# A change to a kernel

A Trainium2 kernel in Tile. Each change is traced through the code before it is run; then its result is given, and at the end why.

## The inputs

From the reference program:

~~~python
D_MODEL = 1024
BATCH = 1
SEQ = 512
DEPTH = 1
GRID_W = 64
D_MIX = 256
N_BRANCH = 4
EPS = 1e-6
HY_ORDER = 2
HY_SHORT = 3
HY_BANDS = 16
HY_EMB = 2 * HY_BANDS + 1
HY_FFN = 64
HY_TARGET = 1e-2
HY_FAST_DECAY = 0.3
HY_SLOW_DECAY = 1.5
FN_GROUPS = 4
MLA_HEADS = 4
MLA_NOPE = 64
MLA_ROPE = 32
MLA_V = 64
MLA_Q_RANK = 256
MLA_KV_RANK = 128
ROPE_THETA = 10000.0
Q_BLOCK = 128
NA_HEADS = 4
NA_HEAD_DIM = D_MIX // NA_HEADS
NA_WIN_R = 8
NA_WIN_C = 16
N_EXPERTS = 16
EC_CAPACITY_FACTOR = 2
D_FF_EXPERT = 1024
PLE_DIM = 256
HY_COLS = 3 * D_MIX
FN_COLS = D_MIX
NA_COLS = 3 * D_MIX
GATE_COLS = N_BRANCH * D_MODEL
IN_SIZES = (HY_COLS, FN_COLS, MLA_Q_RANK, MLA_KV_RANK, MLA_ROPE, NA_COLS, GATE_COLS)
IN_COLS = sum(IN_SIZES)
kernel_name = "hybrid_hyena_fnet_mla_natten_ec_moe_encoder"
~~~

The reference program's inputs, by name, type and shape:

~~~text
x: float32 [1, 512, 1024]
p: float32 [1, 1, 512, 256]
norm1_g: float32 [1, 1024]
w_in: float32 [1, 1024, 6304]
b_gate: float32 [1, 4096]
hy_conv_w: float32 [1, 3, 768]
hy_conv_b: float32 [1, 768]
hf_w1: float32 [1, 33, 64]
hf_b1: float32 [1, 64]
hf_freq: float32 [1, 2, 64]
hf_w2: float32 [1, 64, 64]
hf_b2: float32 [1, 64]
hf_w3: float32 [1, 64, 1024]
hy_skip: float32 [1, 2, 256]
q_norm_g: float32 [1, 256]
w_uq: float32 [1, 256, 384]
kv_norm_g: float32 [1, 128]
w_ukv: float32 [1, 128, 512]
rpb: float32 [1, 4, 15, 31]
w_br: float32 [1, 4, 256, 1024]
w_out: float32 [1, 1024, 1024]
norm2_g: float32 [1, 1024]
w_router: float32 [1, 1024, 16]
w_e_gate: float32 [1, 16, 1024, 1024]
w_e_up: float32 [1, 16, 1024, 1024]
w_e_down: float32 [1, 16, 1024, 1024]
norm3_g: float32 [1, 1024]
w_ple_gate: float32 [1, 1024, 1024]
w_ple_proj: float32 [1, 256, 1024]
final_g: float32 [1024]
~~~

## The kernel

This version passes the check below. Parts that the changes do not touch are left out, as marked.

~~~python
import math
from contextlib import ExitStack, contextmanager, nullcontext
import numpy as np
import concourse.bass as bass
from concourse import mybir
F32 = mybir.dt.float32
F32R = mybir.dt.float32r
I32 = mybir.dt.int32
U32 = mybir.dt.uint32
AF = mybir.ActivationFunctionType
ALU = mybir.AluOpType
AX = mybir.AxisListType
PSUM = bass.MemoryType.PSUM
DRAM = bass.MemoryType.DRAM
D = 1024
T = 512
R, C = 8, 64
EPS = 1e-6
NEG = -1.0e30
TWO_PI_1 = 6.28125
TWO_PI_2 = float(np.float32(2 * math.pi - 6.28125))
TWO_PI_3 = float(np.float32(2 * math.pi - 6.28125 - float(np.float32(2 * math.pi - 6.28125))))
MAGIC = 12582912.0
PI_CLAMP = 3.1415925
TP = np.arange(T)
NAT = (TP % R) * C + TP // R
PAR = np.array([r * C + 2 * c2 + par for par in range(2) for c2 in range(32) for r in range(8)])
BIG = 14
HEAP = 26
MB = 11
NP = 14
LP = 100
FN = (2, 4)
XW = (1, 5, 7)
PW = (3,)
KS = 4
WARM = 4
SOLO = (14, 15)
AGAIN = {(1, 0): "y", (2, 3): "y", (2, 4): "m", (2, 5): "m"}
N_ALL = 14 * 12 - 9
TAIL = (5, 6, 7, 8, 9, 10, 11, 12) + (0, 1, 2, 3) + (13, 4, 5, 6) + (7,) + (8, 9, 10, 11, 12, 13, 4, 5) + (6, 8, 9, 10) + (11,)
HOLD = 4
SOON = 3
FAR = 4096.0
SM = {}
def _smalls_layout():
    off = 0
    for name, n in (("g1", 8), ("bg", 32), ("cw0", 6), ("cw1", 6), ("cw2", 6), ("cb", 6), ("sk", 4), ("qg", 2),
                    ("kg", 1), ("g3", 8), ("g2", 8), ("fr0", 1), ("fr1", 1), ("fb1", 1), ("fb2", 1)):
        SM[name] = (off, n)
        off += n
    return off
NSM = _smalls_layout()
def shape_constants():
    f = np.arange(256)
    c = {}
    tok = PAR.reshape(4, 128)
    ang = 2 * np.pi * (f[None, None, :] + 0.5) * tok[:, :, None] / 1024.0
    c["c_ht"] = np.concatenate([np.cos(ang), np.sin(ang)], axis=2)
    fi = f.reshape(2, 128)
    ai = 2 * np.pi * (fi[:, :, None] + 0.5) * PAR[None, None, :] / 1024.0
    c["c_hi"] = np.stack([np.cos(ai), np.sin(ai)], axis=2) / 512.0
    fo = np.array([r * C + cc for cc in range(C) for r in range(4)])
    af = 2 * np.pi * ((fo[None, None, :] * tok[:, :, None]) % 512) / 512.0
    c["c_ft"] = np.concatenate([np.cos(af), np.sin(af)], axis=2)
    a64 = 2 * np.pi * np.outer(np.arange(64), np.arange(64)) / 64.0
    sc = 1.0 / math.sqrt(512 * 64)
    cc64 = np.zeros((128, 256))
    for g in range(2):
        s = slice(64 * g, 64 * g + 64)
        cc64[s, 64 * g:64 * g + 64] = np.cos(a64) * sc
        cc64[s, 128 + 64 * g:128 + 64 * g + 64] = -np.sin(a64) * sc
    c["c_c64"] = cc64
    f32 = np.float32
    inv = (f32(10000.0) ** (-np.arange(0, 32, 2, dtype=f32) / f32(32))).astype(f32)
    ra = (np.arange(T, dtype=f32)[:, None] * inv).astype(f32)[NAT].T.astype(np.float64)
    co = np.concatenate([np.cos(ra), np.cos(ra)])
    si = np.concatenate([-np.sin(ra), np.sin(ra)])
    c["c_rope"] = np.stack([np.tile(co, (4, 1)), np.tile(si, (4, 1))], axis=1)
    t01 = np.linspace(0.0, 1.0, T, dtype=f32)
    bands = np.linspace(1e-4, 15, 16, dtype=f32)
    za = ((f32(2.0 * math.pi) * np.arange(T, dtype=f32))[:, None] * bands).astype(f32) / f32(T)
    z = np.concatenate([t01[:, None], np.cos(za.astype(np.float64)), -np.sin(za.astype(np.float64))], axis=1)
    c["c_z"] = z[PAR].T
    mx, mn = math.log(1e-2) / 0.3, math.log(1e-2) / 1.5
    dl = np.abs(np.linspace(mn, mx, 256, dtype=f32))
    win = np.exp(-(t01[:, None] * dl).astype(np.float64))
    wb = win.copy()
    wb[0] = 0.0
    c["c_win"] = np.stack([win, wb], axis=1)[PAR].reshape(4, 128, 512).transpose(1, 0, 2)
    q = np.arange(128)
    cl, rq = q // 8, q % 8
    masks = []
    for typ, c0, k0, nk in ((0, 0, 0, 24), (1, 16, 8, 32), (2, 48, 40, 24)):
        cq = c0 + cl
        cs = np.clip(cq - 8, 0, 48)
        ck = k0 + np.arange(nk)
        ok = (ck[None, :] >= cs[:, None]) & (ck[None, :] < cs[:, None] + 16)
        masks.append(np.repeat(np.where(ok, 0.0, NEG), 8, axis=1))
    c["c_mask"] = np.concatenate(masks, axis=1)
    c["c_id"] = np.eye(128)
    c["c_rev"] = np.kron(np.eye(2), np.eye(64)[::-1])
    c["c_nat"] = np.tile(NAT[None, :], (128, 1))
    return {k: np.ascontiguousarray(v, dtype=np.float32) for k, v in c.items()}
def layouts(inp):
    a = {k: np.asarray(v) for k, v in inp.items()}
    x = a["x"][0]
    o = {"x": x}
    o["xT"] = x[NAT].T.reshape(8, 128, T).transpose(1, 0, 2)
    w = a["w_in"][0]
    cols = list(range(0, 768)) + list(range(768, 1024)) + list(range(1024, 1280)) + list(range(1280, 1408))
    pe = np.arange(1408, 1440)
    sw = np.concatenate([pe[16:], pe[:16]])
    cols += list(pe) + list(sw) + list(pe) + list(sw)
    cols += list(range(1440, 2208)) + list(range(2208, 6304))
    wt = w[:, cols].reshape(8, 128, 50, 128).transpose(2, 1, 0, 3).reshape(50, 128, 1024)
    o["w_in"] = wt
    o["w_br"] = a["w_br"][0].reshape(4, 2, 128, 8, 128).transpose(0, 3, 2, 1, 4).reshape(32, 128, 256)
    wuq = a["w_uq"][0].reshape(256, 4, 96)
    nope = wuq[:, :, :64].reshape(256, 256)
    pe = wuq[:, :, 64:]
    pes = np.concatenate([pe[:, :, 16:], pe[:, :, :16]], axis=2)
    wq = np.concatenate([nope, pe.reshape(256, 128), pes.reshape(256, 128)], axis=1)
    o["w_uq"] = wq.reshape(2, 128, 512).transpose(1, 0, 2)
    wkv = a["w_ukv"][0].reshape(128, 4, 128)
    o["w_ukv"] = np.concatenate([wkv[:, :, :64].reshape(128, 256), wkv[:, :, 64:].reshape(128, 256)], axis=1)
    rp = a["rpb"][0]
    pad = np.zeros((4, 15 * 31 + 128), np.float32)
    pad[:, 64:64 + 465] = rp.reshape(4, 465)
    q = np.arange(128)
    cl, rq = q // 8, q % 8
    m, rk = np.arange(32), np.arange(8)
    idx = 64 + (rk[None, None, :] - rq[:, None, None] + 7) * 31 + (m[None, :, None] + 7 - cl[:, None, None])
    o["rpb"] = pad[:, idx].transpose(1, 0, 2, 3).reshape(128, 4, 256)
    o["w_out"] = a["w_out"][0].reshape(4, 2, 128, 2, 512).transpose(3, 0, 2, 1, 4).reshape(8, 128, 1024)
    sm = np.zeros((128, NSM), np.float32)
    def put(name, v):
        off, n = SM[name]
        v = np.asarray(v).reshape(n, -1).T
        sm[:v.shape[0], off:off + n] = v
    put("g1", a["norm1_g"][0])
# ... lines 142 to 162 left out
    gate, up = (a[k][0].reshape(16, 8, 128, 1024) for k in ("w_e_gate", "w_e_up"))
    o["w_gu"] = np.concatenate([gate, up], axis=3)
    o["w_dn"] = a["w_e_down"][0].reshape(16, 4, 2, 128, 1024).transpose(0, 1, 3, 2, 4).reshape(16, 4, 128, 2048)
    o["w_ple_gate"] = a["w_ple_gate"][0].reshape(8, 128, 1024)
# ... lines 167 to 171 left out
def in_order(tc, nc, mark, engine):
    last, on = None, False
    for i in list(nc.cur_bb.bb.instructions):
        if on and i.engine == engine:
            if last is not None:
                tc.add_manual_dep(i, last.name, mybir.DependencyInfo(
                    mybir.DependencyClass.NoSync, mybir.DependencyReason.DATA), reason="in order")
            last = i
        on = on or i is mark
def body(tc, nc, A, out):
    with ExitStack() as ctx:
        _body(ctx, tc, nc, A, out)
def _body(ctx, tc, nc, A, out):
    act, dve, pool, pe, sp = nc.scalar, nc.vector, nc.gpsimd, nc.tensor, nc.sync
    p0 = ctx.enter_context(tc.tile_pool(name="p0", bufs=1))
    dram = ctx.enter_context(tc.tile_pool(name="dram", bufs=1, space=DRAM))
    psum = ctx.enter_context(tc.tile_pool(name="psum", bufs=1, space=PSUM))
    NBANK = {"mm": 2, "pj": 1, "y": 1, "b": 2, "t": 2}
    def ps(tag):
        return psum.tile([128, 512], F32, name=f"ps_{tag}", tag=tag, bufs=NBANK[tag])
    sm = p0.tile([128, NSM], F32, name="sm")
    act.dma_start(sm, A["sm"])
    ident = p0.tile([128, 128], F32, name="ident")
    ones = p0.tile([128, 1], F32, name="ones")
    dve.memset(ones, 1.0)
    rfil = p0.tile([128, 4], F32, name="rfil")
    tiny = ctx.enter_context(tc.tile_pool(name="tiny", bufs=1))
    rbs = p0.tile([128, 512], F32, name="rbs")
    def S(name, i=0):
        o, n = SM[name]
        return sm[:, o + i:o + i + 1]
# ... lines 203 to 207 left out
    hbg = p0.tile([128, 32], F32, name="hbg")
    dve.tensor_scalar(hbg, sm[:, SM["bg"][0]:SM["bg"][0] + 32], 0.5, None, op0=ALU.mult)
    def small(n, tag, dt=F32, bufs=8):
        return tiny.tile([128, 16], dt, name=tag, tag=tag, bufs=bufs)[:, :n]
    def rows(ap, b):
        return bass.AP(tensor=ap.tensor, offset=ap.offset + b * 16 * D, ap=[[D, 16], [C * D, 8], [1, D]])
    def rstd(v, scale, out=None, tag="r", part=None):
        n = v.shape[1]
        ve = small(n, tag + "v", bufs=2)
        if part is None:
            dve.tensor_scalar(ve, v, scale, EPS, op0=ALU.mult, op1=ALU.add)
        else:
            dve.scalar_tensor_tensor(ve, v, scale, part, op0=ALU.mult, op1=ALU.add)
        i = small(n, tag + "i", I32, bufs=2)
# ... lines 222 to 227 left out
        for it in range(3):
            if n == 1:
                dve.scalar_tensor_tensor(t, y, ve, y, op0=ALU.mult, op1=ALU.mult)
            else:
                dve.tensor_mul(t, y, y)
                dve.scalar_tensor_tensor(t, t, -0.5, ve, op0=ALU.mult, op1=ALU.mult)
            y2 = y if it < 2 else out if out is not None else small(n, tag + "o", bufs=2)
            dve.scalar_tensor_tensor(y2, t, 1.5, y, op0=ALU.add, op1=ALU.mult)
            y = y2
        return y
    def row_bcast(r, tag="b"):
        p = ps(tag)
        for b in range(4):
            pe.matmul(p[:, b * 128:(b + 1) * 128], r[:, b:b + 1].to_broadcast([128, 128]), ident,
                      start=True, stop=True)
        return p
    ring = ctx.enter_context(tc.tile_pool(name="ring", bufs=3))
    mpool = ctx.enter_context(tc.tile_pool(name="mp", bufs=1))
    def MT(name, dt=F32):
        return mpool.tile([128, 512], dt, name=name, tag="m", bufs=MB)
    def YT(name, dt=F32R):
        return mpool.tile([128, 512], dt, name=name, tag="y", bufs=8)
    ctxL = ctx.enter_context(ExitStack())
    ctxR = ctx.enter_context(ExitStack())
    hpool = ctxL.enter_context(tc.tile_pool(name="hT", bufs=1))
    wsp = ctxL.enter_context(tc.tile_pool(name="wsplit", bufs=2))
    gp = ctxL.enter_context(tc.tile_pool(name="gp", bufs=1))
    rb = ctxL.enter_context(tc.tile_pool(name="rb", bufs=4))
    ctxB = ctxR.enter_context(ExitStack())
    pin = ctxB.enter_context(tc.tile_pool(name="pin", bufs=8, side="right"))
    heap = ctxB.enter_context(tc.tile_pool(name="heap", bufs=HEAP, side="right"))
    def H(name, dt=F32):
        return heap.tile([128, 512], dt, name=name, tag="h")
    def PIN(name):
        return pin.tile([128, 512], F32, name=name, tag="p")
    def U_():
        return gp.tile([128, 528], F32, name="U", tag="U", bufs=2)
    wq = {}
    spare = []
    def room():
        if not spare:
            t = ring.tile([128, 2048], F32, name="w", tag="w")
            spare.extend([t[:, 0:1024], t[:, 1024:2048]])
        return spare.pop(0)
    def wload(key, src):
        t = room()
        sp.dma_start(t, src)
        wq[key] = t
    def wsplit(key):
        raw = wq.pop(key)
        hi = wsp.tile([128, 1024], F32R, name="whi", tag="whi")
        act.copy(hi, raw)
        lo = wsp.tile([128, 1024], F32R, name="wlo", tag="wlo")
        (pool if key in PW else dve).tensor_sub(lo, raw, hi.bitcast(F32))
        return hi, lo
    def split(name, v, alloc=H, eng=dve):
        n, w = v.shape
        hi = (YT if name == "ht" else alloc)(name + "h", F32R)[0:n, 0:w]
        lo = (YT if name == "P" else MT if name == "M" else alloc)(name + "l", F32R)[0:n, 0:w]
        act.copy(hi, v)
        eng.tensor_sub(lo, v, hi.bitcast(F32))
        return hi, lo
    def mms(p, w, ws, m, ms, start, stop):
        mm3(p, w[0][:, ws], w[1][:, ws], m[0][:, ms], m[1][:, ms], start, stop)
# ... lines 292 to 297 left out
    hhi = [hpool.tile([128, 512], F32R, name=f"hhi{k}") for k in range(8)]
    hlo = [hpool.tile([128, 512], F32R, name=f"hlo{k}") for k in range(8)]
    xt_ = []
    for k in range(8):
        t = PIN("xk")
        sp.dma_start(t, A["xT"][:, k])
        if k in XW:
            wload(XW.index(k), A["w_in"][XW.index(k)])
# ... lines 306 to 315 left out
    for k in range(8):
        s2 = H("sq")
        act.activation(s2, xt_[k], AF.Square)
        if sq is None:
            sq = s2
        else:
            dve.tensor_add(sq, sq, s2)
    w3 = [H("w3a"), H("w3b")]
    for o in range(2):
        sp.dma_start(w3[o][0:64], A["hf_w3"][:, o * 512:(o + 1) * 512])
    win = []
    for i in range(4):
        t = YT("win", F32)
        sp.dma_start(t, A["c_win"][:, i])
        win.append(t)
    ht = []
    for i in range(4):
        t = H("ht")
        sp.dma_start(t, A["c_ht"][i])
        ht.append(t)
    for m in range(3, 6):
# ... lines 337 to 341 left out
    def sin_layer(p, fr, fb):
        a = H("sa")[0:64]
        dve.tensor_scalar(a, p, S(fb)[0:64], S(fr)[0:64], op0=ALU.add, op1=ALU.mult)
        k = H("sk")[0:64]
        dve.tensor_scalar(k, a, 1.0 / (2 * math.pi), MAGIC, op0=ALU.mult, op1=ALU.add)
        dve.tensor_scalar(k, k, MAGIC, None, op0=ALU.subtract)
        for c in (TWO_PI_1, TWO_PI_2, TWO_PI_3):
            dve.scalar_tensor_tensor(a, k, -c, a, op0=ALU.mult, op1=ALU.add)
        dve.tensor_scalar(a, a, PI_CLAMP, -PI_CLAMP, op0=ALU.min, op1=ALU.max)
        act.activation(a, a, AF.Sin)
        return a
    def mm3(p, whi, wlo, mhi, mlo, start, stop):
        pe.matmul(p, whi, mhi, start=start, stop=False)
        pe.matmul(p, whi, mlo, start=False, stop=False)
        pe.matmul(p, wlo, mhi, start=False, stop=stop)
    def proj(whi, wlo, tag="mm"):
        p = ps(tag)
        for k in range(8):
            s = slice(k * 128, (k + 1) * 128)
            mm3(p, whi[:, s], wlo[:, s], hhi[k], hlo[k], k == 0, k == 7)
        return p
    def proj_in(m, dst, view=None):
        p = proj(*(w01[m] if m < 3 else wsplit(m)), "pj" if m == 2 else "mm")
        if view is None:
            dve.tensor_mul(dst, p, rbs)
        else:
            dve.tensor_mul(view(dst), p.rearrange("p (c a r) -> p a c r", a=2, r=8),
                           rbs.rearrange("p (c a r) -> p a c r", a=2, r=8))
    UC = []
    for m in range(6):
        U = U_()
# ... lines 373 to 391 left out
        if m == FN[1]:
            p = ps("b")
            pe.matmul(p[0:64], w1[0:64, 64:128], h1, start=True, stop=True)
            h2 = split("h2", sin_layer(p[0:64], "fr1", "fb2"))
            w3 = [split("w3", w3[o][0:64]) for o in range(2)]
    ht = [split("ht", t) for t in ht]
    Pt, Mt = [], []
    prs = ps("t")
    for i in range(4):
        fb = []
        for o in range(2):
            p = ps("b")
            mms(p, h2, slice(i * 128, (i + 1) * 128), w3[o], slice(0, 512), True, True)
            f = H("fb")
            dve.tensor_mul(f, p, win[i])
            fb.append(f)
        P_, M_, Q_ = H("P"), H("M"), H("Q")
# ... lines 409 to 422 left out
    KR, KI = [], []
# ... lines 424 to 440 left out
    for fc in range(2):
        r = []
        for tab in range(2):
            t = H("hi")
            sp.dma_start(t, A["c_hi"][fc, :, tab])
            r.append(t)
        hi_t.append(r)
# ... lines 448 to 506 left out
    Y = {}
    @contextmanager
    def later(n):
        c = tc.cur_priority
        tc.cur_priority = c + n
        yield
        if n:
            tc.cur_priority = c
    def put_y(n, c, t):
        hi = YT("yh")
        act.copy(hi, t)
        lo = YT("yl")
        dve.tensor_sub(lo, t, hi.bitcast(F32))
        Y[n, c] = hi, lo
# ... lines 521 to 534 left out
    M = [MT(f"M{d}") for d in range(8)]
    first = [True] * 8
    def gates(n):
        wbr = []
        for d in range(8):
            wload(("g", n, d), A["w_in"][18 + n * 8 + d])
            t = rb.tile([128, 256], F32, name="wb", tag="wb")
            sp.dma_start(t, A["w_br"][n * 8 + d])
            wbr.append(t)
        for d in range(8):
            bh = rb.tile([128, 256], F32R, name="bh", tag="bh", bufs=2)
            act.copy(bh, wbr[d])
            bl = rb.tile([128, 256], F32R, name="bl", tag="bl", bufs=2)
            dve.tensor_sub(bl, wbr[d], bh.bitcast(F32))
            p = proj(*wsplit(("g", n, d)))
            g = gp.tile([128, 512], F32, name="sg", tag="sg", bufs=3)
# ... lines 551 to 556 left out
            if first[d]:
                dve.scalar_tensor_tensor(M[d], g, 1.0, q, op0=ALU.add, op1=ALU.mult)
                first[d] = False
            else:
                dve.scalar_tensor_tensor(g, g, 1.0, q, op0=ALU.add, op1=ALU.mult)
                dve.tensor_add(M[d], M[d], g)
# ... lines 563 to 565 left out
    for i in range(2):
        sp.dma_start(rpb[i].rearrange("p (h m) -> p h m", h=2), A["rpb"][:, 2 * i:2 * i + 2])
    mk = [H("mk0"), H("mk1")]
    sp.dma_start(mk[0][:, 0:448], A["c_mask"][:, 0:448])
    sp.dma_start(mk[1][:, 0:192], A["c_mask"][:, 448:640])
    BM = {}
    for typ, (m0, nk, mt, mo) in enumerate(((64, 192, 0, 0), (0, 256, 0, 192), (0, 192, 1, 0))):
        for pair in range(2):
            t = H("BM")
# ... lines 575 to 599 left out
    KB = ((0, 24, 0), (8, 32, 1), (24, 32, 1), (40, 24, 2))
    PIECES = (((0, 64, 0, 0), (64, 192, 1, 0)), ((0, 128, 1, 0), (128, 256, 2, 0)),
              ((0, 128, 2, 0), (128, 256, 3, 0)), ((0, 128, 3, 0), (128, 192, 0, 64)))
    for pair in range(2):
        py = ps("y")
        for b in range(4):
# ... lines 606 to 630 left out
            PTt = H("PTn")
            for i, (a0, a1, vc, ro) in enumerate(PIECES[b]):
                n = a1 - a0
                for hh in range(2):
                    o = i * 256 + hh * 128
                    pe.transpose(pt[0:ro + n, o:o + 128], sv[:, hh, a0 - ro:a1], ident)
                act.copy(PTt[ro:ro + n, i * 256:(i + 1) * 256], pt[ro:ro + n, i * 256:(i + 1) * 256])
            for i, (a0, a1, vc, ro) in enumerate(PIECES[b]):
                n = a1 - a0
                for hh in range(2):
# ... lines 641 to 649 left out
    for i in range(2):
        t = H("rope")
        sp.dma_start(t, A["c_rope"][:, i])
        rope.append(t)
    wuq = []
    for k in range(2):
        t = H("wuq")
        sp.dma_start(t, A["w_uq"][:, k])
        wuq.append(split("wuq", t))
    wukv = H("wukv")
    sp.dma_start(wukv, A["w_ukv"])
    wukv = split("wukv", wukv)
    cs_, sq_ = [], []
# ... lines 663 to 699 left out
    for m in range(4):
# ... lines 701 to 703 left out
        if m < 2:
            act.copy(qT[2 * m][0:64], p[0:64])
            act.copy(qT[2 * m + 1][0:64], p[64:128])
        else:
            t = H("qpe")
            dve.tensor_mul(t, p, rope[m - 2])
# ... lines 710 to 718 left out
    V = [H("V0"), H("V1")]
# ... lines 720 to 726 left out
    for pair in range(2):
        PT = {}
# ... lines 729 to 764 left out
    for i in range(4):
        t = H("ft")
        sp.dma_start(t, A["c_ft"][i])
        ft.append(split("ft", t))
    c64 = H("c64")
    sp.dma_start(c64[:, 0:256], A["c_c64"])
    c64 = split("c64", c64[:, 0:256])
    ut = []
# ... lines 773 to 808 left out
    xr = ctx.enter_context(tc.tile_pool(name="xr", bufs=1, side="right", reuse_waits="tile"))
    X = [xr.tile([128, D], F32, name=f"X{b}") for b in range(4)]
    nat = xr.tile([128, T], F32, name="nat")
    ia = xr.tile([128, 32], F32, name="ia")
    iap = xr.tile([128, 8], F32, name="iap")
    iai = xr.tile([128, 9], I32, name="iai")
    wr = xr.tile([128, 8, 16], F32, name="wr")
    soon = ctx.enter_context(tc.tile_pool(name="soon", bufs=SOON, side="right", reuse_waits="tile"))
    wo = ctxR.enter_context(tc.tile_pool(name="wo", bufs=8, side="right", reuse_waits="tile"))
    def load_out(half):
        r_ = []
        for kp in range(4):
            wload("o", A["w_out"][half * 4 + kp])
            raw = wq.pop("o")
            for kk in range(2):
                r = raw[:, kk * 512:(kk + 1) * 512]
                hi = wo.tile([128, 512], F32R, name="woh", tag="woh")
                act.copy(hi, r)
                lo = wo.tile([128, 512], F32R, name="wol", tag="wol")
# ... lines 828 to 832 left out
    for b in range(4):
        sp.dma_start(X[b], rows(A["x"], b))
    wout = [load_out(0)]
    ctxL.close()
    xl = ctx.enter_context(tc.tile_pool(name="xl", bufs=1, reuse_waits="tile"))
    def XH(name, dt=F32):
        return xl.tile([128, 512], dt, name=name, tag="x", bufs=8)
    xT = [[XH("xT"), XH("xT")] for b in range(4)]
    xe = xl.tile([128, D], F32, name="xe")
    grow = xl.tile([128, D], F32, name="grow")
    same = xl.tile([128, 64], F32, name="same")
    one = xl.tile([128, 128], F32, name="one")
    e6 = [xl.tile([128, 64], F32, name=f"e6{i}") for i in range(2)]
    wgp = ctx.enter_context(tc.tile_pool(name="wgp", bufs=4, reuse_waits="tile"))
    zp = ctx.enter_context(tc.tile_pool(name="zp", bufs=4, reuse_waits="tile"))
    h2d = dram.tile([T, D], F32, name="h2d")
    def ZT(name):
        return zp.tile([128, D], F32, name=name, tag="z")
    pT = ZT("pT")
    wpp = [ZT("wpp") for k in range(2)]
    def bcast_row(t, ap):
        act.dma_start(t, bass.AP(tensor=ap.tensor, offset=ap.offset, ap=[[0, 128], [1, D]]))
    MG = []
# ... lines 856 to 871 left out
    lgw = [xl.tile([128, 64], F32, name=f"lgw{i}") for i in range(2)]
    for i in range(2):
        dve.memset(lgw[i], 0.0)
    h2 = [rbs, MT("h2")]
    def last_rows(h):
        s = slice(h * 512, (h + 1) * 512)
        dve.scalar_tensor_tensor(h2[h], X[3][:, s], r2[:, 3:4], grow[:, s], op0=ALU.mult, op1=ALU.mult)
        act.dma_start(rows(h2d[:], 3)[:, :, s], h2[h])
    ss = small(8, "ss", bufs=1)
    r2 = small(4, "r2", bufs=1)
    lgp = ps("y")
    aTp = ps("pj")
    def sumsq(t, acc, junk):
        act.activation(junk, t, AF.Square, accum_out=acc)
# ... lines 886 to 930 left out
    big = ctx.enter_context(tc.tile_pool(name="big", bufs=BIG // 2 - SOON, side="right", reuse_waits="tile"))
# ... lines 932 to 969 left out
    for b in range(3):
        hb = ZT("h2")
        dve.scalar_tensor_tensor(hb, X[b], r2[:, b:b + 1], grow, op0=ALU.mult, op1=ALU.mult)
        act.dma_start(rows(h2d[:], b), hb)
    with tc.issue_after(last.ins):
        last_rows(1)
    num, numi = small(16, "num", bufs=1), small(16, "numi", I32, bufs=1)
    dst = [num[:, i:i + 1] for i in range(2)]
    dsti = [numi[:, i:i + 1] for i in range(2)]
    tok, far, xi = num[:, 3:5], num[:, 5:7], [numi[:, 2 + b:3 + b] for b in range(2)]
    act.dma_start(tok, bass.AP(tensor=A["c_nat"].tensor, offset=A["c_nat"].offset + 256, ap=[[1, 128], [128, 2]]))
    for i, e in enumerate(SOLO):
        dve.tensor_scalar(dst[i], ia[:, e:e + 1], 2.0, None, op0=ALU.mult)
        dve.tensor_scalar(dst[i][64:128], dst[i][64:128], 1.0, None, op0=ALU.add)
    dve.tensor_copy(dsti[1], dst[1])
    def parts(hi, lo, v):
        act.copy(hi, v)
        dve.tensor_sub(lo, v, hi.bitcast(F32))
    def xpart(b, i):
        p = ps("t")
        for k in range(4):
            pe.transpose(p[:, k * 128:(k + 1) * 128], X[b][:, (4 * i + k) * 128:(4 * i + k + 1) * 128], ident)
        xps[b, i] = MT("xTh", F32R), YT("xTl")
        parts(*xps[b, i], p)
    nsplit, ahead = 0, []
    def gsplit(k, h):
        nonlocal nsplit
        if nsplit < 2:
            gh_.append((MT if nsplit else XH)("gh", F32R))
            gl_.append((MT if nsplit else XH)("gl", F32R))
        hi, lo = gh_[nsplit % 2], gl_[nsplit % 2]
        nsplit += 1
        v = WG[k][:, h * 512:(h + 1) * 512]
        i = act.activation(hi, v, AF.Copy, scale=S("g3", k))
        dve.scalar_tensor_tensor(lo, v, S("g3", k), hi.bitcast(F32), op0=ALU.mult, op1=ALU.subtract)
        return hi, lo, i
    xps, Z, zb, WG = {}, [], {}, []
    def base(i, k0, k1):
        bp, h = divmod(i, 2)
        if k0 == 0:
            zb[i] = [ps("b"), ps("b")]
            if h == 0:
                z = place()
                Z.extend([z[:, 0:1024], z[:, 1024:2048]])
        for k in range(k0, k1):
            gh, gl = (ahead.pop(0) if ahead else gsplit(k, h))[:2]
            for j in range(2):
                hi, lo = xps[2 * bp + j, k // 4]
                t = slice((k % 4) * 128, (k % 4 + 1) * 128)
                mm3(zb[i][j], hi[:, t], lo[:, t], gh, gl, k == 0, k == 7)
        if k1 == 8:
            for j in range(2):
                act.copy(Z[2 * bp + j][:, h * 512:(h + 1) * 512], zb[i][j])
    gh_, gl_ = [], []
    n_w = 0
    def place():
        nonlocal n_w
        n_w += 1
        pos = (n_w - 1) % 14 if n_w <= N_ALL else TAIL[n_w - N_ALL - 1]
        if pos < 4:
            return wgp.tile([128, 2048], F32, name="w3", tag="w3")
        if pos < 7:
            return ring.tile([128, 2048], F32, name="w", tag="w")
        if pos < 7 + SOON:
            return soon.tile([128, 2048], F32, name="w4", tag="w4")
        return big.tile([128, 2048], F32, name="w2", tag="w2")
    def wtile(src):
        t = place()
        sp.dma_start(t, src)
        return t[:, 0:1024], t[:, 1024:2048]
    ys = [MT("ys"), MT("ys")]
    sg = XH("sg")
    hd = XH("hd").rearrange("p (a b c) -> p a b c", a=4, b=2)
    def fetch(j):
        return pool.indirect_dma_start(out=xe, out_offset=None, in_=h2d[:],
                                       in_offset=bass.IndirectOffsetOnAxis(ap=iai[:, j:j + 1], axis=0))
    def fetch_first(par):
        pool.indirect_dma_start(out=xe[0:64], out_offset=None, in_=h2d[:],
                                in_offset=bass.IndirectOffsetOnAxis(ap=iai[0:64, 8 * par:8 * par + 1], axis=0))
    def turn_first():
        p = ps("t")
        for k in range(8):
            pe.transpose(p[:, k * 64:(k + 1) * 64], xe[0:64, k * 128:(k + 1) * 128], ident[0:64, 0:64])
        t = XH("xt")
        act.copy(t[:, 0:256], p[:, 0:256])
        dve.tensor_copy(t[:, 256:512], p[:, 256:512])
        return t
    def turn(j):
        r_ = []
        for i in range(2):
            p = ps("t")
            for k in range(4):
                c = slice((4 * i + k) * 128, (4 * i + k + 1) * 128)
                pe.transpose(p[:, k * 128:(k + 1) * 128], xe[:, c], ident)
            t = XH("xt")
            act.copy(t, p)
            r_.append(t)
        return r_
    def halves(t):
        return [t[:, 0:512], t[:, 512:1024]]
    def early(k):
        if k < 2:
            return [XH("we"), XH("we")]
        if k < 4:
            return [YT("we", F32), YT("we", F32)]
        return [MT("we"), MT("we")]
    early_, first_ = [], []
    def load(e):
        wg, wu, wd = [], [], []
        for k in range(8):
            if (e, k) in AGAIN:
                T_ = YT if AGAIN[e, k] == "y" else MT
                for i, w in enumerate((wg, wu)):
                    w.append([T_("we", F32) for h in range(2)])
                    for h in range(2):
                        c = i * 1024 + h * 512
                        early_.append(sp.dma_start(w[k][h], A["w_gu"][e, k, :, c:c + 512]))
            elif (e, k) == (1, 7):
                for i, w, t in zip(range(2), (wg, wu), (grow, ZT("we"))):
                    w.append(halves(t))
                    with tc.issue_after(first_[-1].ins):
                        early_.append(sp.dma_start(t, A["w_gu"][e, k, :, i * 1024:(i + 1) * 1024]))
            else:
                with tc.issue_after(early_[-1].ins) if e == 2 and k > 5 or e == 3 else nullcontext():
                    for w, t in zip((wg, wu), wtile(A["w_gu"][e, k])):
                        w.append(halves(t))
        if e == 14:
            for i in range(4):
                t = place().rearrange("p (k d) -> p k d", k=2)
                sp.dma_start(t, A["w_ple_gate"][2 * i:2 * i + 2].rearrange("k p d -> p k d"))
                WG.extend([t[:, 0], t[:, 1]])
        for k in range(8):
            if e == 0:
                wd.append(early(k))
                for h in range(2):
                    c = (k % 2) * 1024 + h * 512
                    d = sp.dma_start(wd[k][h], A["w_dn"][e, k // 2, :, c:c + 512])
                    if k == 7:
                        first_.append(d)
            elif k % 2 == 0:
                with tc.issue_after(early_[-1].ins) if e < 3 else nullcontext():
                    wd.extend(halves(w) for w in wtile(A["w_dn"][e, k // 2]))
        return wg, wu, wd
    def up_part(e, xts, w2, acc, k0, k1):
        for k in range(k0, k1):
            if e < 2:
                x = xts[e][:, k * 64:(k + 1) * 64]
            else:
                x = xts[k // 4][:, (k % 4) * 128 + (e % 2) * 64:(k % 4) * 128 + (e % 2 + 1) * 64]
            for t, w in zip(acc, w2):
                for h in range(2):
                    pe.matmul(t[h * 64:(h + 1) * 64], x, w[k][h], start=k == 0, stop=k == 7)
    def gated(acc):
        act.activation(sg, acc[0], AF.Silu)
        dve.tensor_mul(sg, sg, acc[1])
    def up(e, xts):
        wg, wu, wd = load(e)
        acc = ps("mm"), ps("mm")
        up_part(e, xts, (wg, wu), acc, 0, 8)
        gated(acc)
        return wd
    def paired(y, lt, w, k0=0, k1=8, order=range(8)):
        for n, k in list(enumerate(order))[k0:k1]:
            for h in range(2):
                pe.matmul(y[h * 64:(h + 1) * 64], lt[:, k % 4, k // 4, :], w[k][h],
                          start=n == 0, stop=n == 7)
    def hidden():
        p = ps("t")
        for k in range(4):
            pe.transpose(p[:, k * 128:(k + 1) * 128], sg[:, k * 128:(k + 1) * 128], ident)
        act.copy(hd.rearrange("p a b c -> p (a b c)"), p)
    def down(e, wd):
        y = ps("y")
        paired(y, hd, wd)
        if e >= NP:
            return y
        r = slice((e % 2) * 64, (e % 2 + 1) * 64)
        for h in range(2):
            hs = slice(h * 64, (h + 1) * 64)
            act.activation(ys[h][r], y[hs], AF.Copy, scale=ia[hs, 16 + e:17 + e])
    def scatter(s_, hi, lo, add):
        for b in range(4):
            for h in range(2):
                p = ps(("b", "pj", "b", "y")[(2 * b + h) % 4])
                t = s_[:, b * 128:(b + 1) * 128]
                pe.matmul(p, t, hi[h], start=True, stop=False)
                pe.matmul(p, t, lo[h], start=False, stop=True)
                s = slice(h * 512, (h + 1) * 512)
                dve.tensor_add(add[b][:, s], add[b][:, s], p)
    def spread(j):
        sel = MT("sel", F32R)
        dve.tensor_scalar(sel, nat, iap[:, j:j + 1], None, op0=ALU.is_equal)
        yh, yl = [[MT("yh", F32R) for h in range(2)] for i in range(2)]
        for h in range(2):
            parts(yh[h], yl[h], ys[h])
        scatter(sel, yh, yl, X)
    def half(t, q, h):
        if h:
            dve.tensor_scalar(t, q, 0.5, None, op0=ALU.mult)
        else:
            act.activation(t, q, AF.Copy, scale=0.5)
    def project(blocks):
        for b in blocks:
            for h in range(2):
                q = ps(("pj", "y")[h])
                for k in range(2):
                    pe.matmul(q, pT[:, k * 512 + b * 128:k * 512 + (b + 1) * 128],
                              wpp[k][:, h * 512:(h + 1) * 512], start=k == 0, stop=k == 1)
                half(pp[b][h], q, 0)
    def project_rows():
        pg = XH("pg")
        pool.indirect_dma_start(out=pg[:, 0:256], out_offset=None, in_=A["p"],
                                in_offset=bass.IndirectOffsetOnAxis(ap=iai[:, 7:8], axis=0))
        p = ps("t")
        for k in range(2):
            pe.transpose(p[:, k * 128:(k + 1) * 128], pg[:, k * 128:(k + 1) * 128], ident)
        act.copy(pg[:, 256:512], p[:, 0:256])
        for i in range(2):
            q = ps("b")
            for k in range(2):
                t = slice(256 + k * 128 + i * 64, 256 + k * 128 + (i + 1) * 64)
                for h in range(2):
                    pe.matmul(q[h * 64:(h + 1) * 64], pg[:, t], wpp[k][:, h * 512:(h + 1) * 512],
                              start=k == 0, stop=k == 1)
            half(ppg[i], q, i)
    def embed():
        for i in range(2):
            r = slice(i * 64, (i + 1) * 64)
            with tc.issue_after(cast.ins):
                for j in range(2):
                    dve.tensor_copy(one[r, j * 64:(j + 1) * 64], ident[r, r])
        p = ps("t")
        for i, e in enumerate(SOLO):
            v = p[:, i * 64:(i + 1) * 64]
            pe.matmul(v, ia[0:64, e:e + 1].to_broadcast([64, 128]), ident[0:64, 0:64], start=True, stop=True)
            dve.tensor_scalar(e6[i], v, iap[:, 6:7], None, op0=ALU.is_equal)
        dve.tensor_scalar(same, p[:, 64:128], ia[:, 14:15], None, op0=ALU.is_equal)
        dup = num[:, 2:3]
        dve.reduce_sum(dup, same, axis=AX.X)
        dve.scalar_tensor_tensor(dst[0], dup, FAR, dst[0], op0=ALU.mult, op1=ALU.add)
        dve.tensor_copy(dsti[0], dst[0])
    def gather():
        s1, sT = MT("s1"), MT("sT", F32R)
        dve.tensor_scalar(s1, nat, iap[:, 7:8], None, op0=ALU.is_equal)
        p = ps("t")
        for b in range(4):
            pe.transpose(p[:, b * 128:(b + 1) * 128], s1[:, b * 128:(b + 1) * 128], ident)
        act.copy(sT, p)
        for b in range(2, 4):
            dve.reduce_sum(far[:, b - 2:b - 1], sT[:, b * 128:(b + 1) * 128].bitcast(F32), axis=AX.X)
        dve.scalar_tensor_tensor(far, far, FAR, tok, op0=ALU.mult, op1=ALU.add)
        for b in range(2):
            dve.tensor_copy(xi[b], far[:, b:b + 1])
        q = [ps("b"), ps("b")]
        for b in range(4):
            t = sT[:, b * 128:(b + 1) * 128]
            for h in range(2):
                hi, lo = MT("xh", F32R), MT("xl", F32R)
                parts(hi, lo, X[b][:, h * 512:(h + 1) * 512])
                pe.matmul(q[h], t, hi, start=b == 0, stop=False)
                pe.matmul(q[h], t, lo, start=False, stop=b == 3)
        for i in range(2):
            for h in range(2):
                (dve.tensor_copy if h else act.copy)(xg[i][h * 64:(h + 1) * 64], q[h][i * 64:(i + 1) * 64])
    def spread_rows(m, y, t):
        q = ps("b")
        for h in range(2):
            pe.matmul(q[h * 64:(h + 1) * 64], m[h], y[h], start=True, stop=True)
        dve.tensor_add(t, t, q)
    def row_sums(v, tag, junk):
        a = small(2, tag + "a", bufs=2)
        for i in range(2):
            s = slice(i * 256, (i + 1) * 256)
            sumsq(v[:, s], a[:, i:i + 1], junk[:, s])
        return a
    def row_rstd(a, tag):
        q = ps("t")
        for i in range(2):
            pe.matmul(q[:, 0:1], one, a[:, i:i + 1], start=i == 0, stop=i == 1)
        return rstd(q[:, 0:1], 1.0 / D, tag=tag)
    g3 = sm[:, SM["g3"][0]:SM["g3"][0] + 8].rearrange("p (b a c) -> p a b c", b=2, c=1)
    def finish_start(x_, xgT, junk):
        for i in range(2):
            p = ps("t")
            s = slice(i * 256, (i + 1) * 256)
            for k in range(2 * i, 2 * i + 2):
                pe.transpose(p[:, k * 128:(k + 1) * 128], x_[:, k * 128:(k + 1) * 128], ident)
            dve.tensor_mul(*(v[:, s].rearrange("p (a b c) -> p a b c", a=2, b=2) for v in (xgT, p)),
                           g3[:, 2 * i:2 * i + 2].to_broadcast([128, 2, 2, 64]))
        return row_sums(x_, "u", junk)
    def finish_factor(a):
        r = row_rstd(a, "u")
        dve.tensor_scalar(r, r, 0.5, None, op0=ALU.mult)
        return r
    def finish_gate(c, xgT, k0, k1):
        paired(c, xgT.rearrange("p (a b c) -> p a b c", a=4, b=2), [halves(w) for w in WG], k0, k1,
               (0, 4, 1, 5, 2, 6, 3, 7))
    def finish_gated(i, x_, c, r, zg, junk):
        for s in (slice(0, 256), slice(256, 512)):
            act.activation(zg[:, s], c[:, s], AF.Tanh, scale=r)
            dve.scalar_tensor_tensor(zg[:, s], zg[:, s], 1.0, ppg[i][:, s], op0=ALU.add, op1=ALU.mult)
            dve.tensor_add(x_[:, s], x_[:, s], zg[:, s])
        a = row_sums(x_, "w", junk)
        dve.tensor_mul(x_, x_, fin)
        return a
    def finish_end(x_, a):
        dve.tensor_scalar(x_, x_, row_rstd(a, "w"), None, op0=ALU.mult)
    pp = [None] * 4
    with later(LP), tc.issue_after(merge.ins):
        idle = ps("b")
        for i in range(HOLD):
            pe.matmul(idle, h2[0][:, 0:128], h2[0], start=True, stop=True)
    fetch_first(0)
    xts = [turn_first()]
    fetch_first(1)
    mark = nc.cur_bb.bb.instructions[-1]
    for e in range(NP):
        wd = up(e, xts)
        if e % 2 == 0 and e:
            spread(e // 2 - 1)
        if e == 0:
            xts.append(turn_first())
        if e in (2, 3, 4, 5):
            pp[e - 2] = [YT("PP", F32) for i in range(2)] if e < 4 else halves(grow if e < 5 else ZT("pp3"))
            project((e - 2,))
        if e == 1:
            ppg = [rbs, MT("ppg")]
            project_rows()
        if e == 10:
            with tc.issue_after(g.ins):
                embed()
        if e == 12:
            xg = [MT("xg") for i in range(2)]
            gather()
        hidden()
        if e % 2:
            nxt = turn(e // 2 + 1)
        else:
            g = fetch(e // 2 + 1)
        down(e, wd)
        if e % 2:
            xts = nxt
    wg, wu, wd = load(14)
    acc = ps("mm"), ps("mm")
    up_part(14, xts, (wg, wu), acc, 0, 2)
    spread(6)
    for i in range(2):
        spread_rows([e6[i], e6[i]], ys, xg[i])
    for b in range(2):
        xpart(b, 0)
    up_part(14, xts, (wg, wu), acc, 2, 8)
    ahead.extend(gsplit(k, 0) for k in range(2))
    with tc.issue_after(ahead[1][2].ins):
        gated(acc)
    for b in range(2):
        xpart(b, 1)
    base(0, 0, 4)
    hidden()
    base(0, 4, 8)
    y = down(14, wd)
    y14, xgT = xe[:, 0:512], xe[:, 512:1024]
    act.activation(y14, y, AF.Copy, scale=ia[:, 30:31])
    dve.tensor_add(xg[0], xg[0], y14)
    fin = MT("fin")
    for h in range(2):
        hs = slice(h * 64, (h + 1) * 64)
        pool.dma_start(fin[hs], bass.AP(tensor=A["gfb"].tensor, offset=A["gfb"].offset + h * 512, ap=[[0, 64], [1, 512]]))
    gfb = [XH("gfb") for h in range(2)]
    for h in range(2):
        pool.dma_start(gfb[h], bass.AP(tensor=A["gfb"].tensor, offset=A["gfb"].offset + h * 512, ap=[[0, 128], [1, 512]]))
    base(1, 0, 8)
    spread_rows([same[0:64], same[64:128]], [y14[0:64], y14[64:128]], xg[1])
    a14 = finish_start(xg[0], xgT, y14)
    for b in range(2, 4):
        xpart(b, 0)
    wd = up(15, xts)
    r14 = finish_factor(a14)
    for b in range(2, 4):
        xpart(b, 1)
    base(2, 0, 4)
    hidden()
    base(2, 4, 8)
    y = down(15, wd)
    xgT2, zg2 = XH("xgT"), XH("zg")
    for i in range(2):
        s = slice(i * 256, (i + 1) * 256)
        dve.scalar_tensor_tensor(xg[1][:, s], y[:, s], ia[:, 31:32], xg[1][:, s], op0=ALU.mult, op1=ALU.add)
    c14 = ps("pj")
    finish_gate(c14, xgT, 0, 8)
    a15 = finish_start(xg[1], xgT2, zg2)
    a14 = finish_gated(0, xg[0], c14, r14, y14, xgT)
    base(3, 0, 4)
    r15 = finish_factor(a15)
    finish_end(xg[0], a14)
    base(3, 4, 8)
    c15 = ps("mm")
    finish_gate(c15, xgT2, 0, 8)
    finish_end(xg[1], finish_gated(1, xg[1], c15, r15, zg2, xgT2))
    in_order(tc, nc, mark, pe.engine)
    stores = []
    def store(to, at, v, most):
        i = pool.indirect_dma_start(out=to, out_offset=bass.IndirectOffsetOnAxis(ap=at, axis=0), in_=v,
                                    in_offset=None, bounds_check=most, oob_is_err=False)
        for j in stores:
            tc.declare_no_dep(i.ins, j.ins, reason="the stores' rows are disjoint")
        stores.append(i)
    s3 = small(8, "s3", bufs=1)
    for b in range(4):
        for h in range(2):
            s = slice(h * 512, (h + 1) * 512)
            sumsq(X[b][:, s], s3[:, b * 2 + h:b * 2 + h + 1], nat)
    s3b = small(4, "s3b", bufs=1)
    dve.reduce_sum(s3b, s3.rearrange("p (b h) -> p b h", h=2), axis=AX.X)
    r3 = small(4, "r3", bufs=1)
    dve.tensor_scalar(r3, rstd(s3b, 1.0 / D), 0.5, None, op0=ALU.mult)
    for b in range(4):
        s4 = small(2, "s4", bufs=2)
# ... lines 1387 to 1399 left out
        if b < 2:
            sp.dma_start(rows(out, b), X[b])
        else:
            store(out, xi[b - 2], X[b], T - 1)
    for i in range(2):
        store(out.rearrange("t (h d) -> (t h) d", h=2), dsti[i], xg[i], 2 * T - 1)
_OUT = "out_0_dram"
def kernel(**inputs):
# ... lines 1408 to 1412 left out
    for name, v in layouts(inputs).items():
        key = f"in_{name}_dram"
        arrays[key] = v
        aps[name] = nc.dram_tensor(key, v.shape, mybir.dt.from_np(v.dtype), kind="ExternalInput").ap()
    out = nc.dram_tensor(_OUT, (T, D), F32, kind="ExternalOutput").ap()
    with _tile.TileContext(nc) as tc:
        body(tc, nc, aps, out)
    r = _run(nc, [arrays], core_ids=[0])
    return r.results[0][_OUT].reshape(1, T, D)
~~~

## The check

Each version is built for the chip and then run in the instruction-level simulator with its race detector on. The run must end, and the outputs must be finite and agree with the reference within bounds. A version can fail by a data race, a semaphore race, a deadlock, NaN or inf, wrong values, a read of memory that it has not written, or a refusal by the build. The simulator fills memory that was never written with NaN and refuses most reads of bytes that still belong to an earlier tile. Tile gives a tile its slot at its first write; tiles of one tag take their slots in the order in which the code first writes them, while other ready work may be reordered; a deadlock over slots is found when the kernel is built.

## Change 1, to the kernel above

~~~diff
--- before.py
+++ after.py
@@ -37,8 +37,8 @@
 WARM = 4
 SOLO = (14, 15)
 AGAIN = {(1, 0): "y", (2, 3): "y", (2, 4): "m", (2, 5): "m"}
-N_ALL = 14 * 12 - 9
-TAIL = (5, 6, 7, 8, 9, 10, 11, 12) + (0, 1, 2, 3) + (13, 4, 5, 6) + (7,) + (8, 9, 10, 11, 12, 13, 4, 5) + (6, 8, 9, 10) + (11,)
+N_ALL = 14 * 12 - 10
+TAIL = (4, 5, 6, 7, 8, 9, 10, 11) + (12, 13, 0, 1) + (2, 3, 4, 5) + (6,) + (7, 8, 9, 10, 11, 2, 3, 4) + (5, 7, 8, 9) + (10,)
 HOLD = 4
 SOON = 3
 FAR = 4096.0
@@ -1074,8 +1074,9 @@
             return [YT("we", F32), YT("we", F32)]
         return [MT("we"), MT("we")]
     early_, first_ = [], []
-    def load(e):
-        wg, wu, wd = [], [], []
+    ups, downs = {}, {}
+    def load_up(e):
+        wg, wu = [], []
         for k in range(8):
             if (e, k) in AGAIN:
                 T_ = YT if AGAIN[e, k] == "y" else MT
@@ -1084,15 +1085,24 @@
                     for h in range(2):
                         c = i * 1024 + h * 512
                         early_.append(sp.dma_start(w[k][h], A["w_gu"][e, k, :, c:c + 512]))
+            elif (e, k) == (0, 7):
+                wg.append(ys)
+                wu.append(h2)
             elif (e, k) == (1, 7):
                 for i, w, t in zip(range(2), (wg, wu), (grow, ZT("we"))):
                     w.append(halves(t))
                     with tc.issue_after(first_[-1].ins):
                         early_.append(sp.dma_start(t, A["w_gu"][e, k, :, i * 1024:(i + 1) * 1024]))
+                for i, t in enumerate(ys + h2):
+                    with tc.issue_after(early_[-1].ins):
+                        early_.append(sp.dma_start(t, A["w_gu"][0, 7, :, i * 512:(i + 1) * 512]))
             else:
                 with tc.issue_after(early_[-1].ins) if e == 2 and k > 5 or e == 3 else nullcontext():
                     for w, t in zip((wg, wu), wtile(A["w_gu"][e, k])):
                         w.append(halves(t))
+        return wg, wu
+    def load_down(e):
+        wd = []
         if e == 14:
             for i in range(4):
                 t = place().rearrange("p (k d) -> p k d", k=2)
@@ -1109,7 +1119,9 @@
             elif k % 2 == 0:
                 with tc.issue_after(early_[-1].ins) if e < 3 else nullcontext():
                     wd.extend(halves(w) for w in wtile(A["w_dn"][e, k // 2]))
-        return wg, wu, wd
+        return wd
+    def load(e):
+        return *(ups.pop(e) if e in ups else load_up(e)), downs.pop(e) if e in downs else load_down(e)
     def up_part(e, xts, w2, acc, k0, k1):
         for k in range(k0, k1):
             if e < 2:
@@ -1283,6 +1295,7 @@
     xts = [turn_first()]
     fetch_first(1)
     mark = nc.cur_bb.bb.instructions[-1]
+    ups[0], downs[0], ups[1] = load_up(0), load_down(0), load_up(1)
     for e in range(NP):
         wd = up(e, xts)
         if e % 2 == 0 and e:
~~~

### Trace

1. The hunks in order.
   - `N_ALL` drops from 159 to 158 and `TAIL` is rewritten. This touches the pool choice in `place()` (tags w3, w, w4, w2).
   - `load` is split into `load_up` and `load_down`, with dictionaries `ups` and `downs`.
   - A new branch `(0, 7)` appends `ys` and `h2` as weight operands without a DMA. Tags m and `rbs` are touched.
   - In `(1, 7)`, four added SP DMAs fill `ys + h2` from `A["w_gu"][0, 7]`.
   - `load` returns stored lists or loads afresh.
   - Before the loop, `ups[0], downs[0], ups[1]` are filled.

2. Operands of the new DMAs. `ys + h2` is the list ys[0], ys[1], rbs, h2[1], each a [128,512] F32 tile. The source slice `i * 512:(i + 1) * 512` gives gate columns 0–511 and 512–1023 for i=0,1, then up columns 1024–1535 and 1536–2047 for i=2,3. `layouts` concatenates gate then up, so `wg.append(ys)` and `wu.append(h2)` name the right halves. `pe.matmul(..., w[k][h], ...)` takes F32 as for the other k, and N=512 fills one bank. Shapes and values agree.

3. Is `ys` read before written? `load_up(0)` only stores references. The DMAs are traced in `load_up(1)`, which runs before `for e in range(NP)`, hence before `up(0)` traces its k=7 matmuls. Tile therefore records a read after write. The name `h2` still means `[rbs, MT("h2")]` there, in the printed lines. The read is covered.

4. List indices and helpers. `load_down(0)` appends to `first_` at k=7, and runs before `load_up(1)` uses `first_[-1]`. `(1, 0)` is in `AGAIN`, so `early_` is non-empty before any `early_[-1]`. Later `load(1)` pops `ups[1]` and calls `load_down(1)`, whose `issue_after(early_[-1].ins)` now points to the last added DMA on the same SP queue. `return *(...), ...` gives a triple. No empty list or wrong triple appears.

5. Old users of the reused buffers.
   - rbs and h2[1] are read by `last_rows`' DMA into `h2d`, and rbs also by the four `idle` matmuls. All are traced earlier, so the new DMA waits on them as write after read. Does that close a cycle? `idle` lies before `mark`, so `in_order` does not chain it behind `up(0)`; it needs `last_rows(0)` and a b bank, neither dependent on `up(0)`.
   - Afterwards `ppg = [rbs, MT("ppg")]` is written at e=1, after `up(0)`'s reads.
   - `down(0)` writes ys rows 0–63, after the k=7 reads by tracked dependency; `down(1)` writes rows 64–127, so `spread(0)` at e=2 finds both halves rewritten. No stale weight reaches it.

6. Tag m, 11 slots. h2[1] is now held until `up(0)`. `early` k=4..7 takes 8, `ys` takes 2, h2[1] takes 1: 11, all needed at once before `up(0)` k=7 can finish. Can some unprinted m tile live across this point and make 12? In the passing code, `load(2)` writes 4+4 m tiles for (2,4) and (2,5) while `ys` and `ppg[1]` are live: 8+2+1=11, all required for `up(2)`. A longer-lived twelfth tile would already deadlock there. A tile ending earlier, before the loop, cannot wait on `up(0)`. First-write order stays early, ys, ppg; `ppg` waits on tiles freed by `up(0)` and `down(0)`, which precede it. It fits exactly.

7. Tags y, x, z. `early` k=2,3 takes 4 y slots and (1,0) takes 4: 8 of 8, the order unchanged, with no y tile between the old and new places of the call. `turn_first` at e=0 uses tag x, which `load_up(1)` does not. `ZT("we")` follows `pT`, two `wpp` and the three `hb` that rotate through the fourth slot; it waits only on `hb`'s DMA. `grow` waits on the `hb` and `last_rows` reads, not on PE work of the loop. Do these earlier waits block SP ahead of something `up(0)` needs? The only later item it needs is the added quartet, and nothing awaited depends on `up(0)`. No cycle.

8. `place()` before `up(0)`: `load_up(0)` makes 7 tiles (pos 0–6: w3 ×4, w ×3), and `load_up(1)` makes 6 for k=1..6 (pos 7–12: w4 ×3, w2 ×3). That is 13 of 14 slots, so no weight tile waits for another. `load_down(1)` starts at pos 13, then wraps to 0, freed by `up(0)`.

9. Count: 14·12=168, less 4 (early downs), 4 (`AGAIN`), 1 for (1,7), 1 for (0,7) = 158. Since 154=11·14, expert 13's four down tiles have pos 0–3, and the tail begins at 4, matching `TAIL[0]`.

10. The tail needs 8+4+4+1+8+4+1=30 entries; the new tuple has 8+4+4+1+8+4+1=30. Lifetimes by tag follow.
    - w2 (4): expert 14 k=6,7, then WG 0,1 held to the end; expert 15 k=3,4 follow `up(14)`; the last Z takes a slot after `up(15)`, and it is first written at the end of `base(2, 4, 8)`, after `up(15)`.
    - w3 (4): WG 2,3 and expert 14 downs 0,1 wait for `down(13)`; expert 15 k=5,6 wait for `down(14)`.
    - w (3): expert 14 k=0..2; then downs 2,3 and the first Z after those reads; then expert 15 k=7 and its first down tile after `down(14)`. The first Z is written by `base(0, 4, 8)`, before `down(14)` in PE order, and does not need expert 15.
    - w4 (3): expert 14 k=3..5, expert 15 k=0..2, then the last three downs after `up(15)`.
    Every waited release precedes its waiter on PE, so no slot cycle forms. SP order (gate/up, WG, down) keeps the same shape.

11. Ordering between queues. The added DMAs carry NoSync edges only for issue order, but correctness does not rest on them: Tile inserts waits for each data hazard on ys, rbs and h2[1]. The Trainium skill's DMA page says that only the full completion count shows that data has landed; those generated waits supply it before the k=7 matmuls.

12. Weighing. No added space, no illegal operand, and values are unchanged in order of accumulation (k=0..7). The riskiest new access is the quartet into `ys + h2` with tag m filled to 11 of 11; the line that closes it is `mpool.tile(..., tag="m", bufs=MB)` with `MB = 11`, supported by the equal peak at expert 2. Forecast: it should pass, the remaining doubt being unprinted uses around lines 886–969.

Verdict before the run: it passes the check (chance of passing: 88 in 100).

### Result

The version passed the check. It also gave the right result on a Trainium2 chip.

## Why change 1 passed

A near version read memory that it had not written, or went out of bounds:

~~~text
RuntimeError: Attempt to read data for sbuf tensor ys_4694 (id: 858) accessed memory that's potentially conflicting with
  - Ml_4155 (line 247, 
~~~

From that version to this one:

~~~diff
--- before.py
+++ after.py
@@ -1075,6 +1075,7 @@
         return [MT("we"), MT("we")]
     early_, first_ = [], []
-    def load(e):
-        wg, wu, wd = [], [], []
+    ups, downs = {}, {}
+    def load_up(e):
+        wg, wu = [], []
         for k in range(8):
             if (e, k) in AGAIN:
@@ -1100,4 +1101,7 @@
                     for w, t in zip((wg, wu), wtile(A["w_gu"][e, k])):
                         w.append(halves(t))
+        return wg, wu
+    def load_down(e):
+        wd = []
         if e == 14:
             for i in range(4):
@@ -1116,5 +1120,7 @@
                 with tc.issue_after(early_[-1].ins) if e < 3 else nullcontext():
                     wd.extend(halves(w) for w in wtile(A["w_dn"][e, k // 2]))
-        return wg, wu, wd
+        return wd
+    def load(e):
+        return *(ups.pop(e) if e in ups else load_up(e)), downs.pop(e) if e in downs else load_down(e)
     def up_part(e, xts, w2, acc, k0, k1):
         for k in range(k0, k1):
@@ -1290,4 +1296,5 @@
     fetch_first(1)
     mark = nc.cur_bb.bb.instructions[-1]
+    ups[0], downs[0], ups[1] = load_up(0), load_down(0), load_up(1)
     for e in range(NP):
         wd = up(e, xts)
~~~

The easiest place to break is the borrowed weight operand. For `(0, 7)`, `load_up` only does `wg.append(ys)` and `wu.append(h2)`. The bytes come from the DMAs `for i, t in enumerate(ys + h2)`, which sit under `(1, 7)`, in the next expert's load.

The rule, from the code and the checker's description: reads and writes are related in the order they are traced, and a tile gets its slot at its first write. The line that keeps this right is `ups[0], downs[0], ups[1] = load_up(0), load_down(0), load_up(1)`, placed before `for e in range(NP)`. Thus all four DMAs are traced before `up(0)` reads `w[k][h]` at k = 7. `load_down(0)` in the middle also fills `first_` before `first_[-1]` is used.

The near version lacked the split and that line, so expert 1's load ran inside `up(1)`, after `up(0)` had traced its reads. Its message says that a read of `ys` met memory of `Ml`. Line 247 is the `mpool.tile(..., tag="m", bufs=MB)` in `MT`, so that tile is an earlier user of tag m. The cut message does not name the reader, but in the near version the k = 7 matmuls of `up(0)` are the only reads of `ys` traced before any write to it.

Room also holds: 8 `early` tiles, 2 `ys` and 1 `h2[1]` make 11, equal to `MB`.

The trace in hindsight. The forecast was right. Step 3 decided it: `load_up(1)` is traced before `up(0)` reads, and the near run shows the fault that comes when it is not. Step 12 names the quartet into `ys + h2` as the riskiest access but closes it only with the room in tag m, while the near run broke on the trace order of step 3.

The recounts agree: 11 m tiles, 8 y tiles, 13 slots before `up(0)`, `N_ALL` = 158 and 30 entries in `TAIL`.

Step 5 on `last_rows(0)`, step 6 on a possible twelfth m tile and step 7 on z users rest partly on left-out lines. The pass settles for this program that no slot deadlock follows from them. The separate chip run gave the right result.

To carry over. When a weight load is moved into borrowed tiles and its DMA is issued under a later expert's load, check that this load is traced before the first matmul that reads the tiles. Then recount the tag's live tiles and the slot sequence.
